# A change to a kernel

A Trainium2 kernel in raw Bass. Each change is traced through the code before it is run; then its result is given, and at the end why.

## The inputs

From the reference program:

~~~python
D_MODEL = 1024
BATCH = 1
SEQ = 1024
DEPTH = 1
GLA_HEADS = 4
GLA_DK = 64
GLA_DV = 128
GLA_QK_DIM = GLA_HEADS * GLA_DK
GLA_V_DIM = GLA_HEADS * GLA_DV
GATE_RANK = 16
GATE_NORMALIZER = 16.0
CHUNK = 64
CONV_DIM = 512
CONV_WIDTH = 3
IN_SPLITS = (GLA_QK_DIM, GLA_QK_DIM, GLA_V_DIM, GLA_V_DIM, GATE_RANK, CONV_DIM, CONV_DIM, CONV_DIM)
IN_DIM = sum(IN_SPLITS)
MIX_DIM = GLA_V_DIM + CONV_DIM
FFN_HIDDEN = int(math.ceil(8 * D_MODEL / 3 / 256) * 256)
PLE_DIM = 256
NORM_EPS = 1e-6
D_MIX = D_MODEL
HEAD_DIM = 64
W_A = D_MIX // 4
W_B = D_MIX // 4
W_C = D_MIX - W_A - W_B
N_HEADS_A = W_A // HEAD_DIM
N_Q_HEADS = W_C // HEAD_DIM
GQA_GROUP = 4
N_KV_HEADS = N_Q_HEADS // GQA_GROUP
KV_W = N_KV_HEADS * HEAD_DIM
CHUNK_2 = 128
CONV_WIDTH_2 = 31
CONV_PAD = CONV_WIDTH_2 // 2
WINDOW = 128
BLOCK = 128
N_BUCKETS = 32
MAX_DISTANCE = 128
LN_EPS = 1e-5
NEG_INF = -1e30
DEEPNORM_ALPHA = (2 * DEPTH) ** 0.25
DEEPNORM_BETA = (8 * DEPTH) ** -0.25
def setup_inputs(seed=0):
    out = dict(first_inputs(seed))
    for name, value in second_inputs(seed + 1).items():
        if name != "x":
            out[name + "_2"] = value
    return out
def setup_inputs(seed=0):
    import zlib
    import numpy as np
    out = dict(_drawn_inputs(seed))
    spreads = {}
    factors = {'b_gate': 3.565,
     'gn_g': 3.135,
     'ln3_g': 8.0,
     'ln_in_b_2': 2.77,
     'gmlp_ln_g_2': 8.0,
     'gmlp_ln_b_2': 51.005,
     'b_spatial_2': 6.169,
     'conv_b_2': 8.0,
     'conv_ln_g_2': 8.0,
     'conv_ln_b_2': 39.028,
     'attn_sink_2': 64.0,
     'rel_bias_2': 5.439,
     'post_ln_b_2': 2.737}
    for name, (base, spread) in spreads.items():
        noise = np.random.default_rng([zlib.crc32(name.encode()), seed]).standard_normal(out[name].shape)
        drawn = base * np.exp(spread * noise) if base else spread * noise
        out[name] = __import__('jax').numpy.asarray(drawn.astype(out[name].dtype))
    for name, factor in factors.items():
        out[name] = (out[name] * factor).astype(out[name].dtype)
    return out
~~~

## The kernel

This version passes the check below. Parts that the changes do not touch are left out, as marked.

~~~python
import math
from contextlib import ExitStack
import concourse.bass as bass
from concourse import mybir
import numpy as np
F32 = mybir.dt.float32
F32R = mybir.dt.float32r
I32 = mybir.dt.int32
ALU = mybir.AluOpType
ACT = mybir.ActivationFunctionType
AX_X = mybir.AxisListType.X
P = 128
T = 1024
HT = 512
# ... lines 15 to 17 left out
GLA_H, DK, DV = 4, 64, 128
# ... lines 19 to 29 left out
HEADS2, HD = 8, 64
NBLK = T // P
NBUCKET, WINDOW = 32, 128
BAND = 3 * P
# ... lines 34 to 37 left out
for _name, _n in (("ln1", KT), ("ln2", KT), ("ln3", KT), ("lnf", KT), ("lnin_g", KT), ("lnin_b", KT), ("post_g", KT),
                  ("post_b", KT), ("conv", 3 * 4), ("gn", 1), ("conv2", TAPS2 * 2), ("conv2_b", 2), ("cln_g", 2),
                  ("cln_b", 2), ("eps", 1), ("ln_eps", 1), ("ln_rms_eps", 1), ("one", 1)):
    VEC[_name] = sum(n for _, n in VEC.values()), _n
# ... lines 42 to 52 left out
S_PLE = S_PROJ + 2
S_IN2 = S_PLE + 8
S_OUT2 = S_IN2 + 22
SLOTS = S_OUT2 + 8
# ... lines 57 to 61 left out
C_OUT2 = C_IN2 + 22
PARTS = KT - 1
class Tick:
    def __init__(self, eng, sem):
        self.eng, self.sem, self.base, self.k, self.i, self.per = eng, sem, 0, 0, None, 0
# ... lines 67 to 71 left out
    def __call__(self, ins):
        ins.then_inc(self.sem, 1)
# ... lines 74 to 78 left out
    def wait(self, value=None):
        self.eng.wait_ge(self.sem, self.now() if value is None else value)
def build(nc, x_t, p_t, weights, vec, w_gate_up, consts, masks, onehot, window, rel_bias, w_sp, rows, b_sp, bias_scratch,
          out):
    with ExitStack() as ctx:
        def sem(name):
            return ctx.enter_context(nc.semaphore(name))
# ... lines 86 to 88 left out
        def at(name, kb, shape, dt=F32):
            return nc.alloc_sbuf_tensor_at(name, shape, dt, offset=base + int(kb * KB))
# ... lines 91 to 95 left out
        R = at("R", 184, [P, T])
# ... lines 97 to 124 left out
        on = at("on", 198, [P, GLA_H, DV])
# ... lines 126 to 139 left out
        cq, ck, cvT = at("cq", 32, [P, 4, T]), at("ck", 48, [P, T]), at("cvT", 52, [P, T])
        Vt = at("Vt", 56, [P, NBLK, P])
        acc3, mean2 = at("acc3", 32, [P, T]), at("mean2", 36, [P, T])
        t1, t2 = at("t1", 60, [P, T]), at("t2", 56, [P, T])
        avT = at("avT", 188, [P, 2, T])
        vn = at("vn", 8, [P, NBLK, CH2])
        cg = at("cg", 184, [P, 4, T])
        wsp = at("wsp", C0 + 2, [P, 4, P])
        bsp = at("bsp", C0 + 4, [P, 2, P])
        row_t = at("row_t", C0 + 5, [P, 2 * CH2 + HEADS2])
        bst = at("bst", C0 + 7.0625, [P, NBLK, 6])
        bag = at("bag", C0 + 7.25, [P, NBLK, 2])
# ... lines 152 to 165 stand in the diff
        fvec = at("fvec", 118, [HEADS2, 512])
        G = [ctx.enter_context(nc.psum_tensor(f"G{i}", [P, T], F32)) for i in range(2)]
        U = ctx.enter_context(nc.psum_tensor("U", [P, 4, HT], F32))
        U01 = U[:, 0:2, :].rearrange("p a n -> p (a n)")
        U23 = U[:, 2:4, :].rearrange("p a n -> p (a n)")
        S_bank = [U[:, 0, :], U[:, 1, :], G[1][:, 0:HT], G[1][:, HT:T]]
        vec_in, const_in, const2_in, bias_in, x_back, p_in, stored, fvec_out = map(
            sem, ("vec_in", "const_in", "const2_in", "bias_in", "x_back", "p_in", "stored", "fvec_out"))
        x_in = [sem(f"x_in{k}") for k in range(KT)]
        w_in = [sem(f"w_in{u}") for u in range(2)]
        w_hi_done, w_split, w_used = map(sem, ("w_hi_done", "w_split", "w_used"))
        acc_done = sem("acc_done")
        acc_free = [sem(f"acc_free{u}") for u in range(2)]
        op_hi, op_lo = sem("op_hi"), sem("op_lo")
        sq_done, sum_done = sem("sq_done"), sem("sum_done")
        stat_done, root_done, norm_done = map(sem, ("stat_done", "root_done", "norm_done"))
        act_tick, dve_tick = sem("act_tick"), sem("dve_tick")
        f_done, fv_done, ones_done, low_done = map(sem, ("f_done", "fv_done", "ones_done", "low_done"))
        logit_done, sp_done, la_done, cum_done, vtr_done, V_done, sg_done = map(
            sem, ("logit_done", "sp_done", "la_done", "cum_done", "vtr_done", "V_done", "sg_done"))
        D_done, E_done, K_done, kdt_done, kdT_done, lvl_done, lvl_used = map(
            sem, ("D_done", "E_done", "K_done", "kdt_done", "kdT_done", "lvl_done", "lvl_used"))
        o_done, kv_done, st_done, rt_done, on_done, ot_done, out_free, cu_done, tap_done = map(
            sem, ("o_done", "kv_done", "st_done", "rt_done", "on_done", "ot_done", "out_free", "cu_done", "tap_done"))
        sa_done, hid_done, hid_hi, hid_lo, p_hi_done, p_lo_done, sg2_done, h_done = map(
            sem, ("sa_done", "hid_done", "hid_hi", "hid_lo", "p_hi_done", "p_lo_done", "sg2_done", "h_done"))
        part_done, mean_done, d_done, cen_done, var_done, n_done, x2_done = map(
            sem, ("part_done", "mean_done", "d_done", "cen_done", "var_done", "n_done", "x2_done"))
        yb_done, avt_done, avtok_done, bag_done, vrt_done, vn_done, mixa_done, ua_done, cvt_done, Vt_done = map(
            sem, ("yb_done", "avt_done", "avtok_done", "bag_done", "vrt_done", "vn_done", "mixa_done", "ua_done",
# ... lines 196 to 207 stand in the diff
            return vecs[:, bass.ds(VEC[name] + j, 1)]
        def f(ap):
            return ap.bitcast(F32)
        bias_view = bass.AP(bias_scratch.tensor, P - 1, [[512 - 1, P], [P * 512, HEADS2], [1, BAND]])
        block = ctx.enter_context(nc.Block())
        @block.sync
        def _(sp):
            def load(u, s):
                sp.dma_start(raw[:, u, :], weights[bass.ds(s, 1)].rearrange("a p n -> (a p) n")).then_inc(w_in[u], 16)
            sp.dma_start(vecs[:, :], vec).then_inc(vec_in, 16)
# ... lines 218 to 226 left out
            sp.dma_start(lmask[:, :, :], masks[:, 0:LEVELS * P // 2].rearrange("p (l n) -> p l n", l=LEVELS)).then_inc(const_in, 16)
            sp.dma_start(dmask[:, :], masks[:, LEVELS * P // 2:]).then_inc(const_in, 16)
            assert len(small) + 2 == CONSTS
            with sp.Fori(0, (SLOTS - 3) // 2) as i:
                for u in range(2):
                    sp.wait_ge(w_split, 2 * i + u + 1)
                    load(u, 2 * i + 2 + u)
            sp.wait_ge(w_split, SLOTS - 2)
            load(0, SLOTS - 1)
            for k in range(KT):
# ... lines 237 to 242 stand in the diff
                pool.wait_ge(w_in[u], s * 8 + (16 if u == 0 else 8))
                if wait:
                    pool.wait_ge(w_used, s - 1)
                hi, lo = dst
                pool.nop(nofuse=True)
                pool.tensor_scalar(hi, raw[:, u, :], 1.0, None, ALU.mult).then_inc(w_hi_done, 1)
                pool.wait_ge(w_hi_done, s + 1)
                pool.tensor_tensor(lo, raw[:, u, :], f(hi), ALU.subtract).then_inc(w_split, 1)
            bufs = [(w_hi[:, u, :], w_lo[:, u, :]) for u in range(2)]
            split(0, 0, bufs[0], wait=False)
            split(1, 1, bufs[1], wait=False)
            with pool.Fori(0, (S_IN2 - 1) // 2) as i:
                for u in range(2):
                    split(u, 2 * i + 2 + u, bufs[u])
            def subtract_mean(n, m):
                pool.wait_ge(mean_done, n)
                for k in range(KT // 2, KT):
                    pool.tensor_tensor(h[:, k, :], h[:, k, :], m[:, :], ALU.subtract).then_inc(cen_done, 1)
# ... lines 261 to 267 stand in the diff
            subtract_mean(4, mean2)
        @block.tensor
        def _(pe):
            def three(u, c, n, g, hi, lo, k, start, stop, first=False, last=None):
                wh, wl = (w[:, c * P:(c + 1) * P] for w in ((w_hi[:, u, :], w_lo[:, u, :]) if u < 2 else (w3_hi, w3_lo)))
                for w, x, s0, s1 in ((wh, hi, start, False), (wh, lo, False, False), (wl, hi, False, stop)):
                    for b in range(2):
                        mm = pe.matmul(G[g][:, b * HT:(b + 1) * HT], w, x[:, k, b * HT:(b + 1) * HT], start=s0, stop=s1)
                        if first:
                            mm.then_inc(w_used, 1)
                            first = False
                if last is not None:
                    mm.then_inc(last, 1)
            def gemm(u, s, a, g, hi, lo, op=None, free=True, before=None):
                pe.wait_ge(w_split, s + 1)
                if free:
                    pe.wait_ge(acc_free[g], a)
                for k in range(KT):
# ... lines 286 to 289 left out
                    three(u, k, KT, g, hi, lo, k, k == 0, k == KT - 1,
                          first=(k == 0 and not (isinstance(s, int) and s == 0)),
                          last=acc_done if k == KT - 1 else None)
            def gemm4(u, s, a, g, hi, lo, k0):
                pe.wait_ge(w_split, s + 1)
                for b in range(4):
                    gg = (g + b) % 2
                    pe.wait_ge(acc_free[gg], a + (g + b) // 2)
                    for k in range(2):
                        three(u, 2 * b + k, 2, gg, hi, lo, k0 + k, k == 0, k == 1, first=(b == 0 and k == 0),
                              last=acc_done if k == 1 else None)
# ... lines 301 to 315 left out
            with pe.Fori(0, 2) as i:
# ... lines 317 to 339 left out
            with pe.Fori(2, GLA_H) as j:
# ... lines 341 to 346 left out
            with pe.Fori(0, 2) as i:
                tiles_done = 0
                def project(count):
                    nonlocal tiles_done
                    for n, k in (divmod(x, KT) for x in range(tiles_done, tiles_done + count)):
                        u = (n + 1) % 2
                        if k == 0:
                            pe.wait_ge(w_split, 6 * i + S_CONV + n + 1)
                            pe.wait_ge(acc_free[u], 3 * i + (S_CONV + n) // 2)
                        three(u, k, KT, u, A_hi, A_lo, k, k == 0, k == KT - 1, first=(k == 0), last=acc_done if k == KT - 1 else None)
                    tiles_done += count
                def scores(m, grp):
# ... lines 359 to 368 left out
                    for l in levels(grp):
# ... lines 370 to 375 left out
                        for hd in range(GLA_H):
                            r, j = slice(64 * (hd % 2), 64 * (hd % 2) + 64), hd // 2
                            mm = pe.matmul(U[:, hd % 2, at_col + j * P:at_col + (j + 1) * P], kc[r, j, :], qc[r, j, :], start=True, stop=True)
                    mm.then_inc(lvl_done, 1)
                def outputs(m):
# ... lines 381 to 384 left out
                    for j in range(QK_TILES):
                        pe.matmul(U[:, 2, j * 2 * DV:(j + 1) * 2 * DV], qh[:, m % 2, j, :], state[:, j, :],
                                  start=True, stop=False)
                        for r in range(2):
                            hd = 2 * j + r
                            vv = V[:, bass.ds(c, 1), hd * DV:(hd + 1) * DV].rearrange("p a n -> p (a n)")
                            mm = pe.matmul(U[:, 2, hd * DV:(hd + 1) * DV], Ssb[:, m % 2, r, j, :], vv, start=False, stop=(r == 1))
                    mm.then_inc(o_done, 1)
                    for j in range(QK_TILES):
                        vv = V[:, bass.ds(c, 1), j * 2 * DV:(j + 1) * 2 * DV].rearrange("p a n -> p (a n)")
# ... lines 395 to 408 left out
            pe.wait_ge(w_split, S_OUT + 1)
            pe.wait_ge(acc_free[1], S_OUT // 2)
            order = [4, 5, 6, 7, 0, 1, 2, 3]
            for n, k in enumerate(order):
                pe.wait_ge(op_lo, KT + n + 1)
                three(1, k, KT, 1, B_hi, B_lo, k, n == 0, n == KT - 1, first=(n == 0),
                      last=acc_done if n == KT - 1 else None)
            gemm(0, S_OUT + 1, (S_OUT + 1) // 2, 0, B_hi, B_lo)
            with pe.Fori(1, 4) as i:
# ... lines 418 to 431 left out
            with pe.Fori(0, (GROUPS - 1) // 2) as i:
# ... lines 433 to 457 left out
            with pe.Fori(2, 4) as i:
# ... lines 459 to 465 left out
            for k in range(KT):
                for u in (1, 0):
                    if k == 0:
                        pe.wait_ge(w_split, S_IN2 + 2 - u)
                        pe.wait_ge(acc_free[u], a2 + 1 - u)
                    pe.wait_ge(op_lo, 4 * KT + k + 1)
                    three(u, k, KT, u, B_hi, B_lo, k, k == 0, k == KT - 1, first=(k == KT - 1 and u == 0),
                          last=acc_done if k == KT - 1 else None)
            gemm(2, S_IN2 + 2, a2 + 1, 1, B_hi, B_lo)
            gemm(0, S_IN2 + 3, a2 + 2, 0, B_hi, B_lo)
            with pe.Fori(2, 6) as i:
                pair(2 * i + S_IN2, i + a2)
            def projected(*ns):
                for n in ns:
                    pe.wait_ge(acc_free[(n + 1) % 2], (C_IN2 + n) // 2 + 1)
            projected(6, 7)
            for j in range(2):
                for c in range(NBLK):
                    mm = pe.transpose((U01, U23)[j][:, c * P:(c + 1) * P], avT[:, j, c * P:(c + 1) * P], ident[:, :])
            mm.then_inc(avt_done, 1)
            pair(S_IN2 + 12, a2 + 6)
# ... lines 487 to 489 left out
            with pe.Fori(7, 9) as i:
                pair(2 * i + S_IN2, i + a2)
            pe.wait_ge(csum_done, 2)
            sums(U23, t1, cstat)
            pair(S_IN2 + 18, a2 + 9)
            projected(17)
            pe.wait_ge(cmean, 1)
            for c in range(NBLK):
                mm = pe.transpose(U01[:, c * P:(c + 1) * P], cvT[:, c * P:(c + 1) * P], ident[:, :])
            mm.then_inc(cvt_done, 1)
            gemm(1, S_IN2 + 20, a2 + 10, 1, B_hi, B_lo)
# ... lines 501 to 503 left out
            for j in range(2):
                if j == 0:
                    dst = U23
                else:
                    dst = U01
                    pe.wait_ge(Vt_done, 1)
                for c in range(NBLK):
                    for r in range(2):
                        hd = 2 * j + r
                        mm = pe.matmul(dst[64 * r:64 * r + 64, c * P:(c + 1) * P], vn[:, c, hd * HD:(hd + 1) * HD],
                                       wsp[:, hd, :], start=True, stop=True)
# ... lines 515 to 528 stand in the diff
                    if hd == 0 and not (isinstance(n, int) and n < 2):
                        pe.wait_ge(yc_done, n)
                    c0 = (hd % 4) * P + (hd // 4) * HD
                    for kb in range(nkb):
                        vv = Vt[:, bass.ds(kb0 + kb, 1), (hd // 4) * HD:(hd // 4) * HD + HD].rearrange("p a n -> p (a n)")
                        mm = pe.matmul(U[:, 2 + par, c0:c0 + HD], pT[:, hd % 2, kb, :], vv, start=(kb == 0), stop=(kb == nkb - 1))
                    mm.then_inc(pv_done, 1)
                for hd in range(HEADS2):
                    e = n * HEADS2 + hd
                    pe.wait_ge(p_done, e + 1)
                    if not (isinstance(e, int) and e < 2):
                        pe.wait_ge(pT_done, e - 1)
                    for kb in range(nkb):
                        mm = pe.transpose(G[0][:, hd % 2 * HT + kb * P:hd % 2 * HT + (kb + 1) * P],
                                          sS[:, par, hd, kb * P:(kb + 1) * P], ident[:, :])
                    mm.then_inc(pt_done, 1)
                    if hd >= 1:
                        values(hd - 1)
                values(HEADS2 - 1)
            def turn_att(n, par):
                pe.wait_ge(oN_done, n + 1)
                for j in range(4):
                    mm = pe.transpose(U[:, 2 + par, j * P:(j + 1) * P], oN[:, j * P:(j + 1) * P], ident[:, :])
                mm.then_inc(oT_done, 1)
# ... lines 553 to 561 stand in the diff
                qk(n + 2, 1, BAND), turn_att(n, 1), weigh(n + 1, 0, 3, n)
            qk(6, 0, BAND), turn_att(4, 0), weigh(5, 1, 3, 4)
            qk(7, 1, 2 * P), turn_att(5, 1), weigh(6, 0, 3, 5)
            turn_att(6, 0), weigh(7, 1, 2, 6)
            turn_att(7, 1)
            gemm(1, S_OUT2, C_OUT2 // 2, 1, B_hi, B_lo, op=5 * KT)
            gemm(0, S_OUT2 + 1, C_OUT2 // 2 + 1, 0, B_hi, B_lo)
            gemm(1, S_OUT2 + 2, C_OUT2 // 2 + 1, 1, B_hi, B_lo, before=lambda: shift_sum(PARTS + 1, acc3))
            gemm(0, S_OUT2 + 3, C_OUT2 // 2 + 2, 0, B_hi, B_lo)
            with pe.Fori(2, 4) as i:
                gemm(1, 2 * i + S_OUT2, i + C_OUT2 // 2, 1, B_hi, B_lo)
                gemm(0, 2 * i + S_OUT2 + 1, i + C_OUT2 // 2 + 1, 0, B_hi, B_lo)
            last_sums(acc3, 2 * PARTS, 2 * KT, 6 * KT)
        @block.scalar
        def _(act):
            tick = Tick(act, act_tick)
            def squares(src, u, last_wait, scale=1.0):
                act.wait_ge(sum_done, last_wait)
                act.nop(nofuse=True)
                act.activation(sq[:, u, :], src, ACT.Square, scale=scale).then_inc(sq_done, 1)
            act.wait_ge(vec_in, 16)
            for k in range(KT):
                act.wait_ge(x_in[k], 16)
                act.activation(A_hi[:, k, :], h[:, k, :], ACT.Copy, scale=col("ln1", k)).then_inc(op_hi, 1)
# ... lines 586 to 588 left out
            act.wait_ge(acc_done, 1)
            act.activation(glT[0:RANK, :], G[0][0:RANK, :], ACT.Copy).then_inc(acc_free[0], 1)
# ... lines 591 to 594 left out
            act.wait_ge(acc_done, 2)
            act.activation(kT[:, 0, :], G[1][:, :], ACT.Copy).then_inc(acc_free[1], 1)
# ... lines 597 to 603 left out
            tick.wait()
            tick(act.activation(sp_flat, sp_flat, ACT.Exp, scale=-1.0))
            tick.wait()
            act.activation(sp_flat, sp_flat, ACT.Ln, bias=col("one")).then_inc(sp_done, 1)
            def gate_silu(j):
                act.wait_ge(acc_free[0], j + (S_VG + 1) // 2 + 1)
                act.nop(nofuse=True)
                act.activation(tile(sgo, j), gt[:, :], ACT.Silu).then_inc(sg_done, 1)
            def values(j):
                act.wait_ge(vtr_done, j + 1)
                act.nop(nofuse=True)
                act.activation(V[:, :, bass.ds(j * DV, DV)], U01.rearrange("p (c n) -> p c n", c=NCH), ACT.Copy).then_inc(V_done, 1)
            gate_silu(0)
            act.wait_ge(cum_done, 1)
            act.activation(bT[:, :, :].rearrange("p a n -> p (a n)"), logits, ACT.Copy).then_inc(out_free, 1)
            values(0)
            with act.Fori(1, GLA_H) as j:
                gate_silu(j)
                values(j)
            with act.Fori(0, 2) as i:
                tick.enter(i, 4 * 5)
                def decays(m):
                    c = 4 * i + m
                    act.wait_ge(lvl_used, GROUPS1 * c + 1)
                    act.nop(nofuse=True)
                    for dst, src in ((kc, kT), (qc, qT)):
                        act.activation(dst[:, :, :], src[:, :, bass.ds(c * P, P)], ACT.Copy)
                    tick(act.activation(E[:, LEVELS + 1, :, :], bT[:, :, bass.ds(c * P, P)], ACT.Exp))
# ... lines 632 to 634 left out
                def turned(m):
                    act.wait_ge(kdt_done, 4 * i + m + 1)
                    act.activation(kdT[:, :, :].rearrange("p j n -> p (j n)"), U[:, 3, 0:QK_TILES * P], ACT.Copy).then_inc(kdT_done, 1)
                def rms(m):
                    act.wait_ge(o_done, 4 * i + m + 1)
                    for hd in range(GLA_H):
                        tick.wait()
                        tick(act.activation(osq[:, :], U[:, 2, hd * DV:(hd + 1) * DV], ACT.Square, accum_out=ms[:, hd:hd + 1]))
                    tick.wait()
                    act.activation(rs[:, :], ms[:, :], ACT.Sqrt, bias=col("eps"), scale=1.0 / DV).then_inc(rt_done, 1)
                def first_tap(jj):
                    act.wait_ge(cu_done, 2 * i + jj + 1)
                    act.nop(nofuse=True)
                    act.activation(tile(y, 2 * i + jj), cu[:, :], ACT.Copy, scale=col("conv", 2 * i + jj + 2 * 4)).then_inc(tap_done, 1)
# ... lines 649 to 655 left out
            for k in (4, 5, 6, 7, 0, 1, 2, 3):
# ... lines 657 to 661 left out
                act.activation(B_hi[:, k, :], src, ACT.Copy).then_inc(op_hi, 1)
# ... lines 663 to 667 left out
            with act.Fori(0, 4) as i:
                for u in range(2):
                    act.wait_ge(acc_free[1 - u], i + (C_OUT + u) // 2 + 1)
                    act.nop(nofuse=True)
                    act.activation(tile(A_hi, 2 * i + u), tile(h, 2 * i + u), ACT.Copy, scale=col("ln2", 2 * i + u)).then_inc(op_hi, 1)
# ... lines 673 to 675 left out
            def hidden(n, a, kk, buf):
# ... lines 677 to 679 left out
                act.activation(B_hi[:, 2 * buf + kk, :], ft[:, kk, 1, :], ACT.Copy).then_inc(hid_hi, 1)
# ... lines 681 to 683 left out
            for k in range(2):
                act.activation(p_hi[:, k, :], p_raw[:, k, :], ACT.Copy).then_inc(p_hi_done, 1)
            with act.Fori(0, (GROUPS - 1) // 2) as i:
# ... lines 687 to 689 left out
            with act.Fori(0, 4) as i:
                for u in range(2):
                    act.wait_ge(acc_free[1 - u], i + (C_PROJ - 8 + u) // 2 + 1)
                    act.nop(nofuse=True)
                    act.activation(tile(A_hi, 2 * i + u), tile(h, 2 * i + u), ACT.Copy, scale=col("ln3", 2 * i + u)).then_inc(op_hi, 1)
                    squares(tile(h, 2 * i + u), u, 2 * i + 2 * KT + u - 1)
            def projected_p(i):
                for u in range(2):
                    act.wait_ge(acc_done, 2 * i + C_PROJ + u + 1)
                    act.nop(nofuse=True)
                    act.activation(tile(pj[u], i), G[1 - u][:, :], ACT.Copy).then_inc(acc_free[1 - u], 1)
            with act.Fori(0, 3) as i:
# ... lines 702 to 708 left out
            def token_mean(n, dst, features):
                act.wait_ge(stat_done, n)
                act.activation(dst[:, :], U01, ACT.Copy, scale=1.0 / features).then_inc(mean_done, 1)
# ... lines 712 to 720 left out
            with act.Fori(1, 4) as i:
# ... lines 722 to 730 left out
            with act.Fori(0, KT) as k:
                act.wait_ge(n_done, k + 1)
                act.nop(nofuse=True)
                act.activation(tile(h, k), tile(h, k), ACT.Identity, bias=col("lnin_b", k), scale=col("lnin_g", k)).then_inc(x2_done, 1)
                act.wait_ge(x2_done, k + 1)
                act.nop(nofuse=True)
                act.activation(tile(B_hi, k), tile(h, k), ACT.Copy).then_inc(op_hi, 1)
            def read(n, dst, func, scale=1.0):
                g = (n + 1) % 2
                act.wait_ge(acc_done, C_IN2 + n + 1)
                act.activation(dst, G[g][:, :], func, scale=scale).then_inc(acc_free[g], 1)
            read(0, yb[:, 0, :], ACT.Copy)
            read(1, t1[:, :], ACT.Sigmoid)
            read(2, yb[:, 1, :], ACT.Copy)
# ... lines 745 to 757 left out
            for j in range(2):
                act.activation(vn[:, :, j * P:(j + 1) * P], (U01, U23)[j].rearrange("p (c n) -> p c n", c=NBLK), ACT.Copy).then_inc(avtok_done, 1)
            read(12, cq[:, 0, :], ACT.Copy, HD ** -0.5)
            read(13, cq[:, 1, :], ACT.Copy, HD ** -0.5)
# ... lines 762 to 764 left out
            act.activation(t1[:, :], U01, ACT.Copy, scale=1.0 / CH2).then_inc(cmean, 1)
# ... lines 766 to 768 left out
            for n in range(14, 16):
                read(n, cq[:, n - 12, :], ACT.Copy, HD ** -0.5)
            read(16, ck[:, :], ACT.Copy)
            read(17, cvT[:, :], ACT.Copy)
            act.wait_ge(cstat, 2)
            act.activation(t2[:, :], U23, ACT.Sqrt, bias=col("ln_eps"), scale=1.0 / CH2).then_inc(crt, 1)
            read(18, cg[:, 0, :], ACT.Silu)
            read(19, cg[:, 1, :], ACT.Silu)
            for j in range(2):
                act.wait_ge(cn_done, j + 1)
                act.activation(co[:, j, :], co[:, j, :], ACT.Silu, bias=col("cln_b", j), scale=col("cln_g", j)).then_inc(csilu, 1)
            act.wait_ge(cvt_done, 1)
            act.activation(Vt[:, :, :].rearrange("p c n -> p (c n)"), U01, ACT.Copy).then_inc(Vt_done, 1)
            read(20, cg[:, 2, :], ACT.Silu)
            act.wait_ge(fvec_out, 16)
            act.wait_ge(mixa_done, 2)
# ... lines 785 to 790 stand in the diff
                for hd in range(HEADS2):
                    s = sS[:, par, hd, w0:w0 + width]
                    act.activation(s, s, ACT.Exp, bias=nm[:, par, hd:hd + 1], accum_out=den[:, par, hd:hd + 1]).then_inc(p_done, 1)
                act.activation(es[:, par, :], es[:, par, :], ACT.Exp).then_inc(es_done, 1)
            def turned_w(n, nkb):
                for hd in range(HEADS2):
                    e = n * HEADS2 + hd
                    act.wait_ge(pt_done, e + 1)
                    if not (isinstance(e, int) and e < 2):
                        act.wait_ge(pv_done, e - 1)
                    act.activation(pT[:, hd % 2, 0:nkb, :].rearrange("p k n -> p (k n)"),
                                   G[0][:, hd % 2 * HT:hd % 2 * HT + nkb * P], ACT.Copy).then_inc(pT_done, 1)
            exps(0, 0, 0, 2 * P), turned_w(0, 2), exps(1, 1, 0, BAND)
            with act.Fori(0, 2) as i:
                n = 2 * i + 1
                turned_w(n, 3), exps(n + 1, 0, 0, BAND)
                turned_w(n + 1, 3), exps(n + 2, 1, 0, BAND)
            turned_w(5, 3), exps(6, 0, 0, BAND)
            turned_w(6, 3), exps(7, 1, 0, 2 * P), turned_w(7, 2)
            act.wait_ge(yc_done, NBLK + 1)
            for k in range(KT):
                src = ua[:, k, :] if k < 2 else co[:, k - 2, :] if k < 4 else cg[:, k - 4, :]
                act.activation(B_hi[:, k, :], src, ACT.Copy).then_inc(op_hi, 1)
# ... lines 814 to 817 left out
            with act.Fori(1, 4) as i:
# ... lines 819 to 824 left out
            with act.Fori(0, KT) as k:
                act.wait_ge(n_done, k + KT + 1)
                act.nop(nofuse=True)
                act.activation(tile(h, k), tile(h, k), ACT.Identity, bias=col("post_b", k), scale=col("post_g", k)).then_inc(fin_done, 1)
        @block.vector
        def _(dve):
            tick = Tick(dve, dve_tick)
            def read_out(a, g, dst):
                dve.wait_ge(acc_done, a + 1)
# ... lines 834 to 837 left out
            def clear(t):
                tick(dve.memset(t, 0.0))
                tick.wait()
# ... lines 841 to 844 left out
            def low(dst_hi, dst_lo, k_hi, k_lo, src, n, gain=None, done=None):
                dve.wait_ge(op_hi, n + 1)
                if gain is None:
                    ins = dve.tensor_tensor(tile(dst_lo, k_lo), src, f(tile(dst_hi, k_hi)), ALU.subtract)
                else:
                    ins = dve.scalar_tensor_tensor(tile(dst_lo, k_lo), src, gain, f(tile(dst_hi, k_hi)), ALU.mult, ALU.subtract)
# ... lines 851 to 862 left out
            tick.wait()
# ... lines 864 to 869 left out
            for j in range(QK_TILES):
                s = S_KQ + QK_TILES + j
                dve.wait_ge(acc_done, s + 1)
                dve.scalar_tensor_tensor(qT[:, j, :], G[s % 2][:, :], DK ** -0.5, R[:, :], ALU.mult, ALU.mult).then_inc(acc_free[s % 2], 1)
            dve.wait_ge(sp_done, 1)
            dve.scalar_tensor_tensor(la[:, :, :].rearrange("p a n -> p (a n)"), U[:, :, :].rearrange("p a n -> p (a n)"), 0.0,
                                     sp_t[:, :, :].rearrange("p a n -> p (a n)"), ALU.min, ALU.subtract).then_inc(la_done, 1)
            read_out(S_VG, 1, vT[:, :])
            read_out(S_VG + 1, 0, gt[:, :])
            with dve.Fori(1, GLA_H) as j:
# ... lines 880 to 887 left out
            tick.wait()
            dve.memset(Ssb[:, :, :, :, :], 0.0).then_inc(lvl_used, 1)
            dve.memset(state[:, :, :], 0.0).then_inc(st_done, 1)
            with dve.Fori(0, 2) as i:
                tick.enter(i, GLA_TICKS)
                def chunk(t, c):
                    return t[:, :, bass.ds(c * P, P)]
                def halves(t, hw):
                    return t.rearrange("p j (b two n) -> p j b two n", two=2, n=hw)
                def differences(m):
                    c = 4 * i + m
                    b = chunk(bT, c)
                    for l in range(LEVELS):
# ... lines 901 to 903 left out
                        dve.tensor_tensor(e[:, :, :, 0, :], ref, bl[:, :, :, 0, :], ALU.subtract)
                        dve.tensor_tensor(e[:, :, :, 1, :], bl[:, :, :, 1, :], ref, ALU.subtract)
                    last = b[:, :, P - 1:P].broadcast_to([P, QK_TILES, P])
                    dve.tensor_tensor(E[:, LEVELS, :, :], last, b, ALU.subtract).then_inc(D_done, 1)
                def decayed(m, grp):
                    if grp == 0:
                        dve.wait_ge(E_done, 4 * i + m + 1)
                    for l in levels(grp):
                        if l < LEVELS:
                            hw = 64 >> l
                            for r in range(2):
                                rows = slice(64 * r, 64 * r + 64)
# ... lines 916 to 921 left out
                    tick.wait()
# ... lines 923 to 926 left out
                def collect(m, grp):
# ... lines 928 to 930 left out
                    for l in levels(grp):
# ... lines 932 to 941 left out
                        if l % 3:
                            tick.wait()
                        dve.nop(nofuse=True)
# ... lines 945 to 948 left out
                def carry(m):
# ... lines 950 to 953 left out
                    for hd in range(GLA_H):
                        r, j = slice(64 * (hd % 2), 64 * (hd % 2) + 64), hd // 2
                        own = state[r, j, hd % 2 * DV:(hd % 2 + 1) * DV]
                        ins = dve.scalar_tensor_tensor(own, own, el[r, m % 2, j:j + 1], U[r, 3, hd * DV:(hd + 1) * DV], ALU.mult, ALU.add)
                    ins.then_inc(st_done, 1)
                def normed(m):
                    dve.wait_ge(rt_done, 4 * i + m + 1)
                    tick(dve.reciprocal(rs[:, :], rs[:, :]))
                    tick.wait()
# ... lines 963 to 977 left out
                def conv_tap(jj, lag):
# ... lines 979 to 981 left out
                    late = y[:, bass.ds(j, 1), lag:].rearrange("p a n -> p (a n)")
                    tick.wait()
                    tick(dve.scalar_tensor_tensor(late, cu[:, 0:T - lag], col("conv", (2 - lag) * 4 + j), late, ALU.mult, ALU.add))
                def conv_scale(jj):
                    tick.wait()
                    tick(dve.tensor_tensor(tile(y, 2 * i + jj), tile(y, 2 * i + jj), R[:, :], ALU.mult))
                def conv_out(jj):
                    a, n, yj = 6 * i + S_CONV + 3 * jj + 2, 3 * jj + 2, tile(y, 2 * i + jj)
                    tick.wait()
                    dve.wait_ge(acc_done, a + 1)
# ... lines 992 to 1009 left out
            with dve.Fori(0, 4) as i:
                for u in range(2):
                    k = 2 * i + u
                    dve.wait_ge(acc_done, C_OUT + k + 1)
# ... lines 1014 to 1022 left out
            def hidden(n, half, kk, buf):
# ... lines 1024 to 1027 left out
                dve.tensor_tensor(B_lo[:, 2 * buf + kk, :], ft[:, kk, 1, :], f(B_hi[:, 2 * buf + kk, :]), ALU.subtract).then_inc(hid_lo, 1)
            def down(a, tiles):
                for ob in tiles:
                    dve.wait_ge(acc_done, a + ob + 1)
# ... lines 1032 to 1034 left out
            for k in range(2):
                dve.wait_ge(p_hi_done, k + 1)
                dve.tensor_tensor(p_lo[:, k, :], p_raw[:, k, :], f(p_hi[:, k, :]), ALU.subtract).then_inc(p_lo_done, 1)
            with dve.Fori(0, (GROUPS - 1) // 2) as i:
# ... lines 1039 to 1043 left out
            def last_down(k, i, u):
                dve.wait_ge(acc_done, C_PROJ - 8 + k + 1)
                dve.tensor_tensor(tile(h, k), G[1 - u][:, :], tile(h, k), ALU.add).then_inc(acc_free[1 - u], 1)
            last_down(0, 0, 0), last_down(1, 0, 1), add_square(0, 2 * KT, 2 * KT)
            with dve.Fori(1, 4) as i:
# ... lines 1049 to 1051 left out
            with dve.Fori(0, KT) as k:
                low(A_hi, A_lo, k, k, tile(h, k), 3 * KT + k, col("ln3", k))
            def gate_in(k, i, u):
                dve.wait_ge(sg2_done, k + 1)
                tick(dve.tensor_tensor(gs[:, u, :], gs[:, u, :], tile(pj[u], i), ALU.mult))
                tick.wait()
                dve.tensor_tensor(tile(h, k), tile(h, k), gs[:, u, :], ALU.add).then_inc(h_done, 1)
                dve.wait_ge(h_done, k + 1)
            def centre(k):
                dve.scalar_tensor_tensor(tile(h, k), tile(h, k), col("lnf", k), mean[:, :], ALU.mult, ALU.subtract).then_inc(d_done, 1)
            def unshift(total, shift):
                dve.scalar_tensor_tensor(total[:, :], shift[:, :], -2.0, total[:, :], ALU.mult, ALU.add).then_inc(part_done, 1)
            def factor(n_mean, n_stat, n_root, m, free):
# ... lines 1065 to 1067 left out
                tick.wait()
                dve.scalar_tensor_tensor(R[:, :], U23, 1.0 / D, free[:, :], ALU.mult, ALU.subtract).then_inc(var_done, 1)
                less_mean(0, m)
                inverse(n_root)
                tick.wait()
            def less_mean(k, m):
                tick(dve.tensor_tensor(h[:, k, :], h[:, k, :], m[:, :], ALU.subtract))
# ... lines 1075 to 1078 left out
            for k in range(2):
                read_out(C_PLE + k, 1 - k, gs[:, k, :])
                gate_in(k, 0, k)
                if k == 0:
                    tick(dve.tensor_scalar(acc2[:, :], h[:, 0, :], col("lnf", 0), None, ALU.mult))
                    tick.wait()
# ... lines 1085 to 1106 left out
            with dve.Fori(2, 3) as i:
# ... lines 1108 to 1117 left out
            def scaled_half(m, after):
                for k in range(KT // 2):
# ... lines 1120 to 1122 left out
                    if k < KT // 2 - 1:
                        less_mean(k + 1, m)
                        tick.wait()
# ... lines 1126 to 1129 left out
            with dve.Fori(KT // 2, KT) as k:
                scaled(k), low2(k - 1)
            low2(KT - 1)
            def projected(n):
                dve.wait_ge(acc_free[(n + 1) % 2], (C_IN2 + n) // 2 + 1)
            for j in range(2):
                projected(2 * j), projected(2 * j + 1)
# ... lines 1137 to 1139 left out
            for tap in [mid] + [t for t in range(TAPS2) if t != mid]:
                last = tick.now()
                for j in range(2):
# ... lines 1143 to 1146 left out
                    lo, hi = max(0, -o), T - max(0, o)
                    tick.wait(last - 1 + j)
                    tick(dve.scalar_tensor_tensor(co[:, j, lo:hi], yb[:, j, lo + o:hi + o], w, co[:, j, lo:hi], ALU.mult, ALU.add))
            projected(9), projected(10)
            tick(dve.tensor_tensor(ua[:, 0, :], ua[:, 0, :], t2[:, :], ALU.mult))
            projected(11)
            tick(dve.tensor_tensor(ua[:, 1, :], ua[:, 1, :], t1[:, :], ALU.mult))
            tick.wait()
# ... lines 1155 to 1157 left out
            for c in range(NBLK):
                tick(dve.bn_stats(bst[:, c, :], vn[:, c, :]))
            tick.wait()
            for c in range(NBLK):
# ... lines 1162 to 1165 left out
            tick.wait()
            for c in range(NBLK):
                tick(dve.tensor_scalar(vn[:, c, :], vn[:, c, :], bag[:, c, 0:1], vrs[:, c:c + 1], ALU.subtract, ALU.mult))
            tick.wait()
            gain, shift = (row_t[:, s:s + CH2].unsqueeze(1).broadcast_to([P, NBLK, CH2]) for s in (0, CH2))
            tick(dve.tensor_tensor(vn[:, :, :], vn[:, :, :], gain, ALU.mult))
            tick.wait()
            dve.tensor_tensor(vn[:, :, :], vn[:, :, :], shift, ALU.add).then_inc(vn_done, 1)
            dve.wait_ge(cmean, 1)
            for j in range(2):
                dve.tensor_tensor(co[:, j, :], co[:, j, :], t1[:, :], ALU.subtract).then_inc(cd_done, 1)
# ... lines 1177 to 1180 left out
            tick.wait()
            for j in range(2):
                dve.tensor_tensor(co[:, j, :], co[:, j, :], t2[:, :], ALU.mult).then_inc(cn_done, 1)
            projected(4), projected(5)
            for j in range(2):
                dve.wait_ge(csilu, j + 1)
                dve.tensor_tensor(co[:, j, :], co[:, j, :], bgs[:, j, :], ALU.mult).then_inc(cs_done, 1)
            for j in range(2):
                dve.wait_ge(mixa_done, j + 1)
                dve.wait_ge(ua_done, j)
                mixed = (U23, U01)[j].rearrange("p (c n) -> p c n", c=NBLK)
                shift = bsp[:, j, :].unsqueeze(1).broadcast_to([P, NBLK, P])
# ... lines 1193 to 1202 stand in the diff
                for hd in range(HEADS2):
                    dve.wait_ge(s_done, n * HEADS2 + hd + 1)
                    dve.nop(nofuse=True)
                    dve.tensor_tensor_reduce(sS[:, par, hd, 0:width], S_bank[hd % 4][:, 0:width], bias[hd // 4][:, hd % 4, b0:b0 + width],
                                             1.0, sink[:, hd:hd + 1], ALU.add, ALU.max, mx[:, par, hd:hd + 1]).then_inc(sb_done, 1)
                dve.wait_ge(sb_done, (n + 1) * HEADS2)
                tick(dve.tensor_scalar(nm[:, par, :], mx[:, par, :], -1.0, None, ALU.mult))
                tick.wait()
                dve.tensor_tensor(es[:, par, :], sink, nm[:, par, :], ALU.add).then_inc(nm_done, 1)
            def divided(n, par):
                dve.wait_ge(p_done, (n + 1) * HEADS2)
                dve.wait_ge(es_done, n + 1)
                tick(dve.tensor_tensor(den[:, par, :], den[:, par, :], es[:, par, :], ALU.add))
                tick.wait()
                tick(dve.reciprocal(den[:, par, :], den[:, par, :]))
                tick.wait()
                dve.wait_ge(pv_done, (n + 1) * HEADS2)
                if not (isinstance(n, int) and n < 1):
                    dve.wait_ge(oT_done, n)
                heads = "p (j half d) -> p j half d"
                over = den[:, par, :].rearrange("p (half j) -> p j half", half=2).unsqueeze(3).broadcast_to([P, 4, 2, HD])
                dve.tensor_tensor(oN[:, :].rearrange(heads, j=4, half=2), U[:, 2 + par, :].rearrange(heads, j=4, half=2),
                                  over, ALU.mult).then_inc(oN_done, 1)
            def gate(n, par):
                dve.wait_ge(oT_done, n + 1)
                g = cg[:, :, bass.ds(n * P, P)]
# ... lines 1229 to 1245 stand in the diff
                src = ua[:, k, :] if k < 2 else co[:, k - 2, :] if k < 4 else cg[:, k - 4, :]
                low(B_hi, B_lo, k, k, src, 5 * KT + k)
            dve.wait_ge(op_lo, 6 * KT)
            clear(acc[:, :])
            dve.wait_ge(x2_done, KT)
            def summed(k, i, u):
                dve.wait_ge(acc_done, C_OUT2 + k + 1)
                dve.scalar_tensor_tensor(tile(h, k), tile(h, k), ALPHA, G[1 - u][:, :], ALU.mult, ALU.add).then_inc(acc_free[1 - u], 1)
                dve.wait_ge(acc_free[1 - u], i + (C_OUT2 + u) // 2 + 1)
            def centre2(k):
                dve.tensor_tensor(tile(h, k), tile(h, k), mean2[:, :], ALU.subtract).then_inc(d_done, 1)
            def sum_in(k, u):
                if not (isinstance(k, int) and k == KT - 1):
# ... lines 1259 to 1271 left out
            with dve.Fori(1, 3) as i:
# ... lines 1273 to 1282 left out
            with dve.Fori(KT // 2, KT) as k:
                scaled(k)
def kernel(**inputs):
# ... lines 1286 to 1295 left out
    q, k, v, g, lr, cb, cc, cx = np.split(w1, [256, 512, 1024, 1536, 1552, 2064, 2576], axis=1)
# ... lines 1297 to 1303 left out
    wa, wb = np.split(a["w_gate_upffn"][0], 2, axis=1)
# ... lines 1305 to 1314 left out
    au, av, ag, ba, bb, bg, cq, ck, cv, cg = np.split(
        a["w_in_2"][0], [256, 512, 768, 1024, 1280, 1536, 2048, 2176, 2304], axis=1)
    def head_pair(w, j):
        return np.concatenate([w[:, j * HD:(j + 1) * HD], w[:, (4 + j) * HD:(5 + j) * HD]], axis=1)
    slots += [slot(cut(w, j)) for w, j in ((ba, 0), (bb, 0), (ba, 1), (bb, 1), (bg, 0), (bg, 1), (av, 0), (av, 1),
                                           (au, 0), (au, 1), (ag, 0), (ag, 1))]
    slots += [slot(head_pair(cq, j)) for j in range(4)] + [slot(ck), slot(cv)] + [slot(head_pair(cg, j)) for j in range(4)]
# ... lines 1322 to 1324 left out
    assert len(slots) == SLOTS
# ... lines 1326 to 1356 left out
    b_sp = np.repeat(a["b_spatial_2"][0].reshape(2, 2, P), HD, axis=1).transpose(1, 0, 2).reshape(P, 2 * P)
# ... lines 1358 to 1372 left out
~~~

## The check

Each version is built for the chip and then run in the instruction-level simulator with its race detector on. The run must end, and the outputs must be finite and agree with the reference within bounds. A version can fail by a data race, a semaphore race, a deadlock, NaN or inf, wrong values, a read of memory that it has not written, or a refusal by the build. The simulator fills memory that was never written with NaN and refuses most reads of bytes that still belong to an earlier tile.

## Change 1, to the kernel above

~~~diff
--- before.py
+++ after.py
@@ -152,14 +152,17 @@
         vrs = at("vrs", C0 + 7.3125, [P, NBLK])
         bias = [at("bias0", 8, [P, 4, BAND]), at("bias1", 24, [P, 4, BAND])]
         sS = at("sS", 76, [P, 2, HEADS2, BAND])
-        qs = at("qs", 52, [P, 2, 4, P])
+        qs = [at("qs0", 52, [P, 2, 4, P], F32R), at("qs1", 112, [P, 2, 4, P], F32R)]
+        k_hi, k_lo = [at(f"k_hi{g}", kb, [P, T], F32R) for g, kb in ((0, 64), (1, 68))], [
+            at(f"k_lo{g}", kb, [P, T], F32R) for g, kb in ((0, 72), (1, 100))]
+        k0_hi, k0_lo = [at(f"k0_hi{g}", kb, [P, BAND], F32R) for g, kb in ((0, 60), (1, 62))], [
+            at(f"k0_lo{g}", kb, [P, BAND], F32R) for g, kb in ((0, 30), (1, 14))]
         pT = at("pT", 104, [P, 2, 4, P])
         oN = at("oN", 108, [P, HEADS2 * HD])
         mx = at("mx", 110, [P, 2, HEADS2])
         nm = at("nm", 110.25, [P, 2, HEADS2])
         den = at("den", 110.5, [P, 2, HEADS2])
         es = at("es", 110.75, [P, 2, HEADS2])
-        kw = at("kw", 60, [P, 2, BAND])
         oneh = at("oneh", 112, [NBUCKET, 512])
         relb = at("relb", 114, [NBUCKET, HEADS2])
         win = at("win", 115, [HEADS2, 512])
@@ -196,12 +199,15 @@
                   "cvt_done", "Vt_done"))
         csum_done, cstat, cmean, cd_done, csq, crt, cn_done, csilu, cs_done = map(
             sem, ("csum_done", "cstat", "cmean", "cd_done", "csq", "crt", "cn_done", "csilu", "cs_done"))
+        k0_done, k_hi_done, k_lo_done, q_hi_done = map(sem, ("k0_done", "k_hi_done", "k_lo_done", "q_hi_done"))
         qs_done, s_done, sb_done, nm_done, p_done, es_done, pt_done, pT_done, pv_done, oN_done, oT_done, yc_done = map(
             sem, ("qs_done", "s_done", "sb_done", "nm_done", "p_done", "es_done", "pt_done", "pT_done", "pv_done",
                   "oN_done", "oT_done", "yc_done"))
         fin_done = sem("fin_done")
         def tile(t, j):
             return t[:, bass.ds(j, 1), :].rearrange("p a n -> p (a n)")
+        def rows_of(g):
+            return slice(HD * g, HD * g + HD), slice(HD - HD * g, P - HD * g)
         def levels(grp):
             return range(3 * grp, min(3 * grp + 3, LEVELS + 1))
         def col(name, j=0):
@@ -237,6 +243,11 @@
                 sp.wait_ge(fin_done, k + 1)
                 sp.dma_start(out[:, k * T:(k + 1) * T], h[:, k, :]).then_inc(stored, 16)
             sp.wait_ge(stored, 16 * KT)
+        def keys_lo(eng, g):
+            own, other = rows_of(g)
+            eng.wait_ge(k_hi_done, 2 * g + 2)
+            for to in (own, other):
+                eng.tensor_tensor(k_lo[g][to, :], ck[own, :], f(k_hi[g][own, :]), ALU.subtract).then_inc(k_lo_done, 1)
         @block.gpsimd
         def _(pool):
             def split(u, s, dst, wait=True):
@@ -261,7 +272,22 @@
             subtract_mean(2, mean)
             split(0, S_IN2 + 1, bufs[0])
             split(1, S_IN2 + 2, (w3_hi[:, :], w3_lo[:, :]), wait=False)
-            with pool.Fori((S_IN2 + 1) // 2, (SLOTS - 3) // 2) as i:
+            with pool.Fori((S_IN2 + 1) // 2, (S_OUT2 - 1) // 2) as i:
+                for u in range(2):
+                    split(u, 2 * i + 2 + u, bufs[u])
+            def queries_lo(n, par):
+                pool.wait_ge(q_hi_done, 2 * n + 2)
+                pool.nop(nofuse=True)
+                for g in range(2):
+                    own, other = rows_of(g)
+                    pool.tensor_tensor(qs[par][other, g, :, :], cq[own, :, bass.ds(n * P, P)], f(qs[par][own, g, :, :]),
+                                       ALU.subtract).then_inc(qs_done, 1)
+            queries_lo(0, 0), queries_lo(1, 1)
+            keys_lo(pool, 1)
+            with pool.Fori(1, NBLK // 2) as i:
+                for u in range(2):
+                    queries_lo(2 * i + u, u)
+            with pool.Fori((S_OUT2 - 1) // 2, (SLOTS - 3) // 2) as i:
                 for u in range(2):
                     split(u, 2 * i + 2 + u, bufs[u])
             split(0, SLOTS - 1, bufs[0])
@@ -515,14 +541,18 @@
                 mm.then_inc(mixa_done, 1)
             gemm(0, S_IN2 + 21, a2 + 11, 0, B_hi, B_lo)
             def qk(n, par, width):
-                pe.wait_ge(qs_done, n + 1)
+                pe.wait_ge(qs_done, 2 * n + 2)
                 for hd in range(HEADS2):
-                    j, r = hd % 4, slice(HD * (hd // 4), HD * (hd // 4) + HD)
+                    j, g = hd % 4, hd // 4
+                    if isinstance(n, int) and n < 2:
+                        hi, lo = k0_hi[g][:, 0:width], k0_lo[g][:, 0:width]
+                    else:
+                        hi, lo = (t[g][:, bass.ds(n * P - P, width)] for t in (k_hi, k_lo))
                     e = n * HEADS2 + hd
                     if not (isinstance(e, int) and e < 4):
                         pe.wait_ge(sb_done, e - 3)
-                    pe.matmul(S_bank[hd % 4][:, 0:width], qs[r, par, j, :], kw[r, par, 0:width],
-                              start=True, stop=True).then_inc(s_done, 1)
+                    pe.matmul(S_bank[hd % 4][:, 0:width], qs[par][:, g, j, :], hi, start=True, stop=False)
+                    pe.matmul(S_bank[hd % 4][:, 0:width], qs[par][:, g, j, :], lo, start=False, stop=True).then_inc(s_done, 1)
             def weigh(n, par, nkb, kb0):
                 def values(hd):
                     pe.wait_ge(pT_done, n * HEADS2 + hd + 1)
@@ -553,9 +583,11 @@
             projected(20)
             pe.wait_ge(yc_done, 1)
             pe.wait_ge(Vt_done, 1)
+            pe.wait_ge(k0_done, 4)
             qk(0, 0, 2 * P)
             qk(1, 1, BAND)
             weigh(0, 0, 2, 0)
+            pe.wait_ge(k_lo_done, 4)
             with pe.Fori(0, 2) as i:
                 n = 2 * i + 1
                 qk(n + 1, 0, BAND), turn_att(n - 1, 0), weigh(n, 1, 3, n - 1)
@@ -785,6 +817,11 @@
             act.wait_ge(cs_done, 2)
             for g in range(2):
                 act.dma_start(bias[g][:, :, :], bias_view[:, 4 * g:4 * g + 4, :]).then_inc(bias_in, 16)
+            act.wait_ge(acc_done, C_OUT2)
+            for g in range(2):
+                own, other = rows_of(g)
+                for to in (own, other):
+                    act.activation(k_hi[g][to, :], ck[own, :], ACT.Copy).then_inc(k_hi_done, 1)
             read(21, cg[:, 3, :], ACT.Silu)
             def exps(n, par, w0, width):
                 act.wait_ge(nm_done, n + 1)
@@ -1193,10 +1230,20 @@
                 tick(dve.tensor_tensor(t1[:, :].rearrange("p (c n) -> p c n", c=NBLK), mixed, shift, ALU.add))
                 tick.wait()
                 dve.tensor_tensor(ua[:, j, :], ua[:, j, :], t1[:, :], ALU.mult).then_inc((ua_done, yc_done)[j], 1)
-            def queries(n, par, width=BAND):
-                k0 = n * P - P if not (isinstance(n, int) and n == 0) else 0
-                dve.tensor_copy(kw[:, par, 0:width], ck[:, bass.ds(k0, width)])
-                dve.tensor_copy(qs[:, par, :, :], cq[:, :, bass.ds(n * P, P)]).then_inc(qs_done, 1)
+            def first_keys():
+                for g in range(2):
+                    own, other = rows_of(g)
+                    for to in (own, other):
+                        tick(dve.tensor_copy(k0_hi[g][to, :], ck[own, 0:BAND]))
+                tick.wait()
+                for g in range(2):
+                    own, other = rows_of(g)
+                    for to in (own, other):
+                        dve.tensor_tensor(k0_lo[g][to, :], ck[own, 0:BAND], f(k0_hi[g][own, :]), ALU.subtract).then_inc(k0_done, 1)
+            def queries(n, par):
+                for g in range(2):
+                    own, _ = rows_of(g)
+                    dve.tensor_copy(qs[par][own, g, :, :], cq[own, :, bass.ds(n * P, P)]).then_inc(q_hi_done, 1)
             def biased(n, par, b0, width):
                 if not (isinstance(n, int) and n < 2):
                     dve.wait_ge(pt_done, (n - 1) * HEADS2)
@@ -1229,17 +1276,19 @@
                 dve.tensor_tensor(g, g, U[:, 2 + par, :].rearrange("p (j n) -> p j n", j=4), ALU.mult).then_inc(yc_done, 1)
             sink = row_t[:, 2 * CH2:]
             dve.wait_ge(yc_done, 1)
-            queries(0, 0, 2 * P), queries(1, 1)
+            queries(0, 0), first_keys()
+            dve.wait_ge(acc_done, C_OUT2)
+            queries(1, 1)
             dve.wait_ge(bias_in, 16 * 2)
-            projected(20), projected(21)
-            biased(0, 0, P, 2 * P), queries(2, 0), biased(1, 1, 0, BAND), divided(0, 0)
+            projected(20)
+            biased(0, 0, P, 2 * P), queries(2, 0), keys_lo(dve, 0), biased(1, 1, 0, BAND), divided(0, 0)
             with dve.Fori(0, 2) as i:
                 tick.enter(i, ATT_TICKS)
                 n = 2 * i + 1
                 queries(n + 2, 1), biased(n + 1, 0, 0, BAND), gate(n - 1, 0), divided(n, 1)
                 queries(n + 3, 0), biased(n + 2, 1, 0, BAND), gate(n, 1), divided(n + 1, 0)
                 tick.leave(2)
-            queries(7, 1, 2 * P), biased(6, 0, 0, BAND), gate(4, 0), divided(5, 1)
+            queries(7, 1), biased(6, 0, 0, BAND), gate(4, 0), divided(5, 1)
             biased(7, 1, 0, 2 * P), gate(5, 1), divided(6, 0)
             gate(6, 0), divided(7, 1), gate(7, 1)
             for k in range(KT):
~~~

### Trace

1. The hunks, in order.
- Allocation: `qs` becomes two F32R tensors [P,2,4,P] at 52 and 112 KiB. New are `k_hi` (64, 68), `k_lo` (72, 100), `k0_hi` (60, 62) and `k0_lo` (30, 14). `kw` goes.
- New semaphores `k0_done`, `k_hi_done`, `k_lo_done`, `q_hi_done`; new helper `rows_of`.
- `keys_lo(eng, g)`: two subtractions into `k_lo[g]`.
- Pool: the split loop is cut at `(S_OUT2 - 1) // 2`, with `queries_lo` and `keys_lo(pool, 1)` between the parts.
- PE: `qk` waits `qs_done >= 2n+2` and issues two 128-row matmuls per head into `S_bank`; waits on `k0_done` and `k_lo_done` are added.
- ACT: four copies into `k_hi` after `acc_done >= C_OUT2`.
- DVE: `first_keys` and a new `queries`; `projected(21)` is removed; `keys_lo(dve, 0)` is added.

2. Arithmetic. `rows_of(0)` gives own 0:64, other 64:128; `rows_of(1)` gives the reverse. `qs[par][:, g]` holds q_hi in own rows and q_lo in other rows. Keys are copied to both halves. The contraction over 128 rows gives (q_hi+q_lo)·k_hi, then (q_hi+q_lo)·k_lo, so the sum is q·k. Each head has its bank alone with `start=True` first, so the accumulation is sound. Blocks 0 and 1 both start at key 0, which `k0_*` covers. Block 7 reads 768:1024, inside T.

3. Operand legality. The subtractions take both inputs from `own`, so their start partitions agree. The Trainium skill, "VectorE: DVE Perf Modes", states that the compiler compares the start partitions of the SBUF inputs, and these pass that test. The outputs start at 0 or 64. Pool already writes `w_lo` with a `tensor_tensor`, but on the same partitions. A Pool output in the other half from its inputs is new; the Trainium skill does not say whether the build allows it, so this stays an open risk.

4. Space and overlaps.
- `qs0` 52–56 lies over `cvT`. DVE writes it after `yc_done >= 1`, which follows `mixa_done >= 2`; PE issued that after `Vt_done`, and so after the transposes.
- `k0_hi` 60–61.5 and 62–63.5 lie over `t1`, last read by the instruction that raises `yc_done` to 1.
- `k0_lo[0]` 30–31.5 starts where `bias1` (24 + 6) ends; `k0_lo[1]` 14–15.5 starts where `bias0` ends, over `vn` (8–16), whose readers finished at `mixa_done = 2`.
- `k_hi`, `k_lo` and `qs1` (112–116) lie over regions whose owners are partly left out. Each first write follows `acc_done >= C_OUT2`, directly or through `k_hi_done` and `q_hi_done`. `read(21)` waits on `C_IN2 + 22`, the same number, so the last projection has finished.

5. Query handshake. `queries(n)` raises `q_hi_done` to 2n+2; Pool waits for that and raises `qs_done` to 2n+2 over n = 0, 1, then 2..7 from `Fori(1, 4)`. Is `qs[0]` overwritten while `qk(0)` reads it? `queries(2, 0)` follows `biased(0)`, which waited `s_done >= 8`. `queries(3, 1)` follows `biased(1)` and `s_done >= 16`. Pool's write follows DVE's through `q_hi_done`, which closes the reuse.

6. Deadlock in the keys. PE waits `k_lo_done >= 4` after `weigh(0)`. DVE's `keys_lo(dve, 0)` comes after `biased(0)` and needs `k_hi_done >= 2`; Pool's needs 4. ACT raises these before `read(21)`, and the only wait the change adds in front of them is the one on `acc_done`. The single wait is for the full 4, so the mix of two incrementing engines is not ambiguous. No cycle here.

7. Pool loop split. With S_IN2 odd (`split(0, S_IN2 + 1, ...)` uses buffer 0, an even slot), S_OUT2 = S_IN2 + 22 is odd. The first loop's last trip is i = (S_OUT2−3)/2, slots S_OUT2−1 and S_OUT2. The latter waits `w_used >= S_OUT2 − 1`, met when gemm S_IN2+21 starts. Pool then reaches `queries_lo`. The second loop begins at slot S_OUT2+1, with no gap or repeat.

8. The removed `projected(21)`, first duty: the PSUM bank. It waits `acc_free[0] >= (C_IN2+21)//2 + 1`, raised by `read(21)`, which reads `G[0]` and writes `cg[:, 3, :]`. PE writes `G[0]` in `weigh(0)` only after `p_done >= 1`, an ACT instruction issued after `read(21)`. DVE reads `S_bank` = U banks 0, 1 and `G[1]`, never `G[0]`. DVE's `gate(0)` reads `cg` after `divided(0)` waited `p_done >= 8`. These hold through ACT's in-order queue.

9. Second duty: the same-engine order on ACT. `exps` waits `nm_done`, and touches `sS`, `nm`, `den`, `es`; none is written by `read(21)`. The `k_hi` copies read `ck`, written by ACT's own `read(16)`. ACT later waited `cn_done`, which follows `crt`, raised by an ACT instruction after `read(16)`. That chain closes it. DVE and Pool read `ck` after the `csilu` chain or `k_hi_done`; `dve.wait_ge(csilu, ...)` covers DVE.

10. Third duty: who owns the bytes of `sS` (76–100)? `biased(0)` writes there after `s_done`, and PE issues `qk(0)` after gemm 21 in program order. DVE also now waits `acc_done >= C_OUT2` before `queries(1, 1)`, so the projection's reads are complete before any `sS` write.

11. `keys_lo(dve, 0)` neighbours. It reads `ck` and `k_hi[0]` under `k_hi_done >= 2` and writes `k_lo[0]` 72–76, which ends where `sS` begins. `k_lo[1]` 100–104 ends where `pT` begins. `first_keys` reads `k0_hi` only after `tick.wait()`. Its four extra ticks fall before the loop, and `Tick.enter` is left out. `qk(0)` follows `k0_done >= 4`; `qk(2)` follows `k_lo_done >= 4`, which implies all four `k_hi` copies.

12. `qs1` over `oneh`, `relb`, `win` (112–117). Their readers' lines are left out. They feed `fvec`, and ACT's `fvec_out` wait precedes the bias load. PE's reads of them precede gemm 21 by `acc_done`. If this region is also a weight buffer for the first output slot, `split` of slot S_OUT2 (odd, `bufs[1]`) would be live during attention. The addresses of `w_hi`, `w_lo`, `raw` are left out; the printed lines show no clash.

13. Cross-core Pool hazard. The Trainium skill, "GPSIMD Engine Reference", warns that consecutive Pool instructions are not ordered across cores through SBUF. In `queries_lo`, g = 0 writes `qs[par][64:128, 0]` and g = 1 reads `qs[par][64:128, 1]`, different bytes. `keys_lo` reads only `ck` and `k_hi`. No Pool instruction reads what its neighbour wrote.

14. Weighing. No printed line shows an unordered pair, a wait cycle or a wrong index. The riskiest new access is Pool's write of q_lo into `qs[par][other, ...]` while earlier matmuls used that buffer; `pool.wait_ge(q_hi_done, 2 * n + 2)`, behind DVE's `s_done` waits, closes it. Remaining possibilities, ranked: a build refusal of the partition-shifted Pool output, then an overlap with unprinted buffers at 64–76 or 100–116 KiB. The forecast is a pass.

Verdict before the run: it passes the check (chance of passing: 62 in 100).

### Result

The version failed with a data race.

~~~text
RaceCondition: Serialization hazard (Pool instruction with Q7 core 4 writing SBUF partitions 64-79 then Pool instruction with Q7 core 0 writing SBUF partitions 64-79): the earlier instruction is Pool instruction #273 and engine Pool is only synchronized with Pool instructions through #272 when the current instruction issues; two Q7 cores both reading, or both writing, the same 16 SBUF partitions at the same time can corrupt data and hang the Pool engine (seen on trn2 hardware). Make the Pool engine wait for the earlier instruction's completion before it issues the current one.
Earlier instruction:
I-315 :  PL TensorTensor wait:S[w_hi_done]>=R[Pool_tmp_312] out=[dt.float32r@w_lo_56_set+1024:[[2048, 128], [1, 1024]]] in=[dt.float32@raw_54_set+1024:[[2048, 128], [1, 1024]], dt.float32@w_hi_55_set+1024:[[2048, 128], [1, 1024]]] op=AluOpType.subtract  update:S[w_split]++1
Current instruction:
I-320 :  PL TensorTensor out=[dt.float32r@qs0_127_set+65536:[[1024, 64], [1, 512]]] in=[dt.float32@cq_107_set:[[4096, 64], [1024, 4], [1, 128]], dt.float32@qs0_127_set:[[1024, 64], [1, 512]]] op=AluOpType.subtract  update:S[qs_done]++1
~~~

## Trying a fix

The earlier instruction, Pool #273, is the `w_lo` subtraction of the last `split` before `queries_lo(0, 0)`, on 128 partitions: its core 4 writes 64-79. The current one writes `qs[0][64:128, 0]`; cores are counted from the operand's start partition, so its core 0 writes 64-79. `q_hi_done` comes from DVE, and Pool's last wait on itself, `w_hi_done`, covers only #272. The cut in the split loop set this off. A repair can supply a wait on `w_split`: the last slot is S_OUT2, so S_OUT2 + 1. The same slip stands at the other cut, where the full-width `tensor_scalar` follows `queries_lo(7)`; `qs_done` is then 2 * NBLK = 16. Between half-width instructions core k keeps to partitions 16k and 64+16k onwards, so two waits, one per change of width, are enough.

~~~diff
--- before.py
+++ after.py
@@ -283,4 +283,5 @@
                     pool.tensor_tensor(qs[par][other, g, :, :], cq[own, :, bass.ds(n * P, P)], f(qs[par][own, g, :, :]),
                                        ALU.subtract).then_inc(qs_done, 1)
+            pool.wait_ge(w_split, S_OUT2 + 1)
             queries_lo(0, 0), queries_lo(1, 1)
             keys_lo(pool, 1)
@@ -288,4 +289,5 @@
                 for u in range(2):
                     queries_lo(2 * i + u, u)
+            pool.wait_ge(qs_done, 2 * NBLK)
             with pool.Fori((S_OUT2 - 1) // 2, (SLOTS - 3) // 2) as i:
                 for u in range(2):
~~~

Both waits count increments that Pool's own earlier instructions raise, so each is satisfiable and completes every instruction before the change of width. The two `keys_lo` instructions precede later `queries_lo` instructions, which the second wait covers. A wrong count would deadlock or leave the race, but slots and blocks give S_OUT2 + 1 and 16. The larger risk is a fault this early stop hid: an overlap with a left-out buffer, or the tick counts. A pass is likelier. Chance of passing: 77 in 100.

The patched version passed the check.

The pass shows that the reported race is closed and that no other failure lies behind it under the check; the patched version was not run on a chip. The wait on `w_split` is the cure: it counts the completion of the very subtraction that the message names, and it gives up only the overlap across the first change of width.

The sentence "The same slip stands at the other cut" was wrong. There the next `split` takes slot S_OUT2 + 1, and before its `tensor_scalar` it already waits for `w_used` at S_OUT2. PE raises that count with the first matmul of `gemm(1, S_OUT2, ...)`. PE issues that matmul after `qk(7, ...)` waited for `qs_done` at 16 and after its wait for `k_lo_done` at 4. So Pool was already ordered after all its half-width instructions through PE, and the added wait on `qs_done` only repeats that order. The core arithmetic shows that different cores meet on the same partitions at this cut, but not that a wait was missing. No further place shows in the printed lines.

## Why change 1 failed

The rule comes from the message: two Q7 cores must not both read, or both write, the same 16 partitions at once, even in different tensors. The Trainium skill, "GPSIMD Engine Reference", states that consecutive Pool instructions are no barrier between cores. In the kernel before the change the printed Pool operands all span the full 128 partitions, so each core kept its own 16. The message says that the pattern can corrupt data and hang the Pool engine, as seen on trn2 hardware.

The trace in hindsight. Step 13 went wrong. It cited the right page, then closed on "No Pool instruction reads what its neighbour wrote." It tested only byte overlap, and only among the added instructions. It never set `queries_lo(0, 0)` against the `split` before it, though step 7 found that neighbour ("Pool then reaches `queries_lo`").

Step 3 saw that "A Pool output in the other half from its inputs is new" but filed it as a build risk alone; the build accepted it. The shift is not what decides: the operand starts at partition 64, so the cores are counted from there.

Step 14 was false in turn. "No printed line shows an unordered pair" overlooks the `w_split` subtraction and the first `queries_lo` subtraction. It also held Pool's q_lo write closed by `q_hi_done` after weighing it only against earlier matmuls. The patched version leaves `k_lo_done` as one semaphore with the single wait for 4, and passes, which bears out step 6 on that wait.

To carry over. When a change adds a GpSimd instruction with an operand that starts at another partition than those of its Pool neighbours, count the cores from each operand's start. Where two different cores would both read, or both write, the same 16 partitions, check that Pool is ordered after the earlier instruction's completion, even where the tensors differ. A wait on its completion semaphore gives that order, and so does a wait on another engine that has itself waited on that semaphore.
